# A change to a kernel

A Trainium2 kernel in Tile. Each change is traced through the code before it is run; then its result is given, and at the end why.

## The inputs

From the reference program:

~~~python
D_MODEL = 1024
BATCH = 1
SEQ = 1024
DEPTH = 1
CTX_LEN = 256
GRID_W = 64
HEAD_DIM = 128
N_HEADS_GDN = 4
N_HEADS_RET = 4
W_GDN = N_HEADS_GDN * HEAD_DIM
W_RET = N_HEADS_RET * HEAD_DIM
MIX_WIDTH = W_GDN + W_RET
IN_COLS = 4 * W_GDN + 4 * N_HEADS_GDN + 4 * W_RET
CONV_K = 5
CHUNK = 64
D_FF = ((8 * D_MODEL + 3 * 256 - 1) // (3 * 256)) * 256
ROPE_THETA = 10000.0
ROPE_SEQ_PAIRS = 16
ROPE_ROW_PAIRS = 24
ROPE_COL_PAIRS = 24
HALF = HEAD_DIM // 2
NORM_EPS = 1e-6
HEAD_DIM_2 = 64
ROPE_BASE = 10000.0
EPS = 1e-6
BLK = 128
A_HEADS = 8
A_KV_HEADS = 2
WINDOW = 128
SSM_HEADS = 16
SSM_HEADDIM = 64
SSM_INNER = SSM_HEADS * SSM_HEADDIM
SSM_GROUPS = 2
SSM_STATE = 128
SSM_CONV = 3
SSM_CHUNK = 128
SSM_BC = SSM_GROUPS * SSM_STATE
SSM_XBC = SSM_INNER + 2 * SSM_BC
C_HEADS = 8
C_KV_HEADS = 2
D_FF_2 = 2816
FFN_CONV = 3
A_Q_W = A_HEADS * HEAD_DIM_2
A_KV_W = A_KV_HEADS * HEAD_DIM_2
C_Q_W = C_HEADS * HEAD_DIM_2
C_KV_W = C_KV_HEADS * HEAD_DIM_2
def setup_inputs(seed=0):
    out = dict(first_inputs(seed))
    for name, value in second_inputs(seed + 1).items():
        if name != "x":
            out[name + "_2"] = value
    return out
def setup_inputs(seed=0):
    import zlib
    import numpy as np
    out = dict(_drawn_inputs(seed))
    spreads = {}
    factors = {'gdn_norm_g': 3.543,
     'ret_norm_g': 3.171,
     'ctx_2': 5.016,
     'norm1_2': 4.718,
     'norm2_2': 3.719,
     'a_sink_2': 8.0,
     'ssm_conv_b_2': 8.0,
     'ssm_D_2': 8.0,
     'ssm_norm_2': 7.468,
     'c_q_norm_2': 8.0,
     'c_k_norm_2': 8.0,
     'ffn_conv_b_2': 8.0}
    for name, (base, spread) in spreads.items():
        noise = np.random.default_rng([zlib.crc32(name.encode()), seed]).standard_normal(out[name].shape)
        drawn = base * np.exp(spread * noise) if base else spread * noise
        out[name] = jnp.asarray(drawn.astype(out[name].dtype))
    for name, factor in factors.items():
        out[name] = (out[name] * factor).astype(out[name].dtype)
    return out
~~~

## The kernel

This version passes the check below. Parts that the changes do not touch are left out, as marked.

~~~python
import itertools
from contextlib import ExitStack
import numpy as np
import concourse.bass as bass
import concourse.bacc as bacc
import concourse.tile as tile
from concourse import mybir
from concourse.bass_utils import run_bass_kernel_spmd
F32 = mybir.dt.float32
F32R = mybir.dt.float32r
BF16 = mybir.dt.bfloat16
I32 = mybir.dt.int32
# ... lines 13 to 15 left out
PSUM = bass.MemoryType.PSUM
DRAM = bass.MemoryType.DRAM
P = 128
DM = 1024
KT = DM // P
L = 1024
LC = 256
T = L + LC
NCH = T // P
# ... lines 25 to 35 left out
        self.parts, self.at, self.n = [], {}, 0
    def add(self, name, a):
        a = np.ascontiguousarray(a, dtype=np.float32).reshape(P, -1)
        self.at[name] = (self.n, self.n + a.shape[1])
# ... lines 40 to 112 left out
    return np.ascontiguousarray(t.reshape(2, 8, P, 2, 32).transpose(2, 0, 1, 3, 4), dtype=np.float32)
# ... lines 114 to 155 left out
class Kern:
    def __init__(self, nc, tc, ctx, ins, out, pat, cat, tap=None):
        self.nc, self.tc, self.ctx, self.d, self.out = nc, tc, ctx, ins, out
        self.pat, self.cat, self.taps = pat, cat, tap or {}
        self.pools = {}
        self.bufs = {}
        self.uid = 0
    def pool(self, name, bufs=1, ctx=None, **kw):
        p = (ctx or self.ctx).enter_context(self.tc.tile_pool(name=name, bufs=bufs, reuse_waits="tile", **kw))
        self.pools[name] = p
        return p
    def t(self, pool, shape, tag, dt=F32, bufs=None):
        self.uid += 1
        bufs = self.bufs.get((pool, tag), bufs)
        kw = {} if bufs is None else {"bufs": bufs}
        return self.pools[pool].tile(list(shape), dt, name=f"{tag}_{self.uid}", tag=tag, **kw)
    def tap(self, name, ap):
        if name in self.taps:
            self.nc.sync.dma_start(self.taps[name], ap)
    def pc(self, name):
        a, b = self.pat[name]
        return self.par[:, a:b]
# ... lines 178 to 187 left out
        for _ in range(3):
# ... lines 189 to 213 left out
        nc.scalar.activation(t, x, AF.Tanh, scale=0.5)
        nc.vector.scalar_tensor_tensor(out=out, in0=t, scalar=1.0, in1=x, op0=ALU.add, op1=ALU.mult)
        nc.vector.tensor_scalar(out=out, in0=out, scalar1=0.5, scalar2=None, op0=ALU.mult)
    def weight(self, dram, pool="w", tag="", split=0, into=None):
        nc = self.nc
        r = self.t("w", (P, KT, P), "wr")
        hi, lo = into or (self.t(pool, (P, KT, P), n + tag, F32R) for n in ("wh", "wl"))
        nc.sync.dma_start(r.rearrange("p (m k) c -> p m k c", m=split) if split else r, dram)
        nc.scalar.copy(hi, r)
        nc.vector.tensor_sub(lo, r, hi)
        return hi, lo
    def gemm(self, w, act, n, nk=KT, tag="g"):
        hi, lo = w
        ps = self.t("psum", (P, 512), tag)
        i, last = 0, 3 * nk - 1
        for a, b in ((hi, act[0]), (hi, act[1]), (lo, act[0])):
            for k in range(nk):
                self.nc.tensor.matmul(ps[:, :n], a[:, k], b[:, k], start=i == 0, stop=i == last)
                i += 1
        return ps[:, :n]
    def adaln_head(self, dram, sc, bias, out):
        nc = self.nc
        ps = self.t("psum", (P, 512), "md")
        for m0 in (0, 4, 8, 12):
# ... lines 238 to 247 left out
            for j in range(2):
# ... lines 249 to 253 left out
                for i, m in enumerate(mv):
                    at = 2 * (m0 + m) + j
# ... lines 256 to 265 left out
        ps = self.t("psum", (P, 512), tag)
# ... lines 267 to 275 left out
        ps = self.t("psum", (P, 512), tag)
# ... lines 277 to 280 left out
    def normalise(self, x, n):
        r = self.norm_rows(x, n)
        R = self.rows_bcast(r, n // P)
# ... lines 284 to 292 left out
    def split(self, hi, lo, src):
        self.nc.scalar.copy(hi, src)
        self.nc.vector.tensor_sub(lo, src, hi)
# ... lines 296 to 305 left out
    def H(self):
        return self.t("H", (P, KT, 512), "H", F32R)
    def block1_mixer(self):
# ... lines 309 to 318 left out
        self.mod2 = self.t("const", (P, 32), "mod2")
        self.mod2h = self.t("const", (P, 16, 2), "mod2h")
        ada = self.t("const", (P, 16, 2), "ada1")
        gs = self.t("const", (P, KT, 2), "gs1")
# ... lines 323 to 346 left out
        with ExitStack() as s1:
# ... lines 348 to 353 left out
            A, K, B = self.gdn_gemm, self.gdn_keys, self.gdn_blocks
# ... lines 355 to 401 left out
    def dram(self, name, shape):
        return self.t("dram", shape, name)
    def ab_part(self, act, n, out):
        ps = self.t("psum", (P, 512), "g")
# ... lines 406 to 418 left out
    def rope(self, out, ps, tab, n, scale=1.0):
# ... lines 420 to 445 left out
    def gates(self):
# ... lines 447 to 450 left out
        ps = self.t("psum", (P, 512), "mb")
# ... lines 452 to 454 left out
        pv = ps[:, :160].rearrange("p (c x d h) -> p x d h c", c=NCH, x=2, d=2)
# ... lines 456 to 466 left out
        A = self.t("small", (P, 8), "g_A")
# ... lines 468 to 470 left out
        ps = self.t("psum", (P, 512), "mb")
# ... lines 472 to 489 left out
        ps = self.t("psum", (P, 512), "mb")
# ... lines 491 to 499 left out
        for j, dst in ((1, self.k_d[h]), (2, self.v_d[h]), (0, self.q_d[h]), (3, self.z_d[h])):
# ... lines 501 to 521 left out
        acc = self.t("mix", (P, T + 2), "acc")[:, 0:L]
# ... lines 523 to 527 left out
    def slot(self, n=T, tag="s"):
# ... lines 529 to 543 left out
    def decay(self, h, d, c0, m, rows_first, tag="s"):
# ... lines 545 to 549 left out
        for c in range(n):
            nc.scalar.activation(ch(s, c), ch(s, c), AF.Exp, bias=self.gcol(self.g_nG if rows_first else self.g_G, h, d, c0 + c),
                                 scale=1.0 if rows_first else -1.0)
# ... lines 553 to 592 left out
        ps = self.t("psum", (P, 512), "mb")
# ... lines 594 to 622 left out
    def spill(self, dst, h, j, src, c0=0):
        n = src.shape[1] // P
        self.nc.sync.dma_start(dst[c0:c0 + n, :, h, j].rearrange("c p t -> p c t"), c3(src))
    def gdn_blocks(self, h):
# ... lines 627 to 642 left out
        for j in range(31):
            n = 31 - j
            tp = self.t("mix", (P, 256), "subst")
# ... lines 646 to 653 left out
    def gdn_inverse(self, h):
# ... lines 655 to 657 left out
        for b, m in self.banks():
            for d in range(2):
                n = m * P
                D, DT = self.bd
                for q in range(4):
                    r = slice(32 * q, 32 * q + 32)
                    sl = slice(16 * d + b, 16 * d + b + m)
                    nc.scalar.copy(D[r, :m, r], Dc.rearrange("p (m c) -> p m c", c=32)[r, sl])
                    nc.scalar.copy(DT[r, :m, r], DTc.rearrange("p (m c) -> p m c", c=32)[r, sl])
                def mm(lhs, rhs):
# ... lines 668 to 694 left out
    def gdn_step(self, i, cs, S):
# ... lines 696 to 719 left out
        for d, c in dirs:
            pv = bank("mb")
# ... lines 722 to 821 left out
    def ret_states(self, h):
# ... lines 823 to 832 left out
        for j, (src, dst) in enumerate(((kfm, ktm), (vfm, vtm))):
# ... lines 834 to 836 left out
        R = []
        for d in range(2):
# ... lines 839 to 842 left out
            for i in range(NCH - 1):
# ... lines 844 to 848 left out
                dst = ch(sta, nx - 2) if nx >= 2 else self.t("ret", (P, P), "R")
# ... lines 850 to 856 left out
    def ret_out(self, h):
# ... lines 858 to 898 left out
        nc.vector.tensor_tensor(out=c3(o), in0=c3(o), in1=mu.unsqueeze(2).to_broadcast([P, 8, P]), op=ALU.subtract)
        self.head_out(o, 4 + h, self.rng, z, "r")
    def ret_consts(self):
# ... lines 902 to 904 left out
        nc.vector.tensor_scalar(out=t, in0=self.pc("ret_decay_logit"), scalar1=-1.0, scalar2=None, op0=ALU.mult)
# ... lines 906 to 908 left out
        nc.scalar.activation(gc, lg, AF.Exp, scale=float(P))
        ze = self.t("small", (P, 8), "r_ze")
        for e in range(8):
            nc.scalar.activation(ze[:, e:e + 1], self.cc("colf" if e < 4 else "colb"), AF.Exp, scale=lg[:, e:e + 1])
# ... lines 913 to 915 left out
        nc.vector.tensor_scalar(out=self.gng, in0=self.pc("gdn_norm_g"), scalar1=0.5, scalar2=None, op0=ALU.mult)
        nc.vector.tensor_scalar(out=self.rng, in0=self.pc("ret_norm_g"), scalar1=0.5, scalar2=None, op0=ALU.mult)
    def block_diagonals(self):
        self.bd = []
        for j in range(2):
            b = self.t("mix", (P, 4, P), f"bd{j}")
            self.nc.gpsimd.memset(b, 0.0)
            self.bd.append(b)
    def load_half(self, drams):
        hi, lo = (self.t("H", (P, 4, L), "H", F32R) for _ in range(2))
        for t in range(4):
            r = self.t("w", (P, KT, P), "wr").rearrange("p a b -> p (a b)")
            self.nc.sync.dma_start(r, drams[t])
            self.split(hi[:, t], lo[:, t], r)
        return hi, lo
    def add_to_x(self, ps, g, f, m):
        x = self.xt[f][:, m]
        self.nc.vector.scalar_tensor_tensor(out=x, in0=ps, scalar=g[:, m:m + 1], in1=x, op0=ALU.mult, op1=ALU.add)
    def project_halves(self, ys, w, g, after):
        with ExitStack() as s:
            self.pool("wo", ctx=s)
            for h, y in enumerate(ys):
                load = lambda q: self.weight(w[2 * q:2 * q + 2, :, 4 * h:4 * h + 4].rearrange("m p k c -> p m k c"), split=2,
                                             **({} if h == 0 else {"pool": "wo", "tag": str(q)}))
                act = [tuple(a[:, :, f * 512:f * 512 + 512] for a in y) for f in range(2)]
                mm = lambda ws, m, f: self.add_to_x(self.gemm(tuple(a[:, 4 * (m % 2):4 * (m % 2) + 4] for a in ws), act[f], 512, nk=4), g, f, m)
                if h == 0:
                    for m in range(8):
                        if m % 2 == 0:
                            ws = load(m // 2)
                        for f in range(2):
                            mm(ws, m, f)
                else:
                    ws = [load(q) for q in range(4)]
                    for f in range(2):
                        for m in range(8):
                            mm(ws[m // 2], m, f)
                        after(f)
    def block1_rest(self):
        nc = self.nc
        self.nrm = ExitStack()
        self.nrm_pool(self.nrm, side="right")
        gs = self.t("small", (P, KT), "gs_ffn")
        g2 = self.t("small", (P, KT), "g2_ffn")
        nc.vector.scalar_tensor_tensor(out=gs, in0=self.mod1[:, 16:24], scalar=1.0, in1=self.pc("norm_ffn_g"), op0=ALU.add, op1=ALU.mult)
        hs = []
        self.project_halves(self.yh, self.d["w_out"], self.mod1[:, 0:8], lambda f: hs.append(self.norm_mod(self.xt[f], gs, self.mod1[:, 8:16])))
        for f in range(2):
            self.tap(f"xmid{f}", self.xt[f])
        with ExitStack() as s3:
            self.ffn_pool(s3)
            self.boundary_consts()
            self.ffn(hs, g2, lambda m: self.d["w_ffn_in"][m], lambda m: self.d["w_ffn_in"][NF + m], self.d["w_ffn_out"], None,
                     self.boundary, self.ffn1_extra(g2))
            self.ctx2_scan()
    def ffn1_extra(self, g2):
        yield from self.adaln_dve("ada_tail", self.sc1, "ada_b", 16, range(24, 32), self.mod1, "ffn")
        self.nc.vector.tensor_scalar(out=g2, in0=self.mod1[:, 24:32], scalar1=0.5, scalar2=None, op0=ALU.mult)
        yield from self.adaln_dve("mod_head", self.sc2, "b_mod_2", 0, range(16), self.mod2h, "ffn")
        yield from self.ctx2_norm()
        yield from self.adaln_dve("mod_tail", self.sc2[:, :, 0], "b_mod_2", 16, range(32), self.mod2, "ffn")
# ... lines 977 to 990 stand in the diff
        self.mean_eps(ms, ps[:, 0:4])
        self.rsqrt(r, ms, 4)
        return self.apply_norm(x, self.rows_bcast(r, 4), gs, sh)
    def apply_norm(self, x, R, gs, sh):
        nc = self.nc
        hi, lo = self.H(), self.H()
        for k in range(KT):
            t = self.t("nrm", (P, 512), "nt")
            nc.vector.tensor_tensor(out=t, in0=x[:, k], in1=R, op=ALU.mult)
            nc.scalar.activation(t, t, AF.Identity, bias=sh[:, k:k + 1], scale=gs[:, k:k + 1])
            self.split(hi[:, k], lo[:, k], t)
        return hi, lo
    def ffn(self, hs, g2, w_gate, w_up, w_down, conv, after, extra=()):
        nc = self.nc
        extra = iter(extra)
        groups, at = [], 0
        for n in (4, 4, 4, 4, 2, 4):
            groups.append(range(at, at + n))
            at += n
        for g in groups:
            hid = {m: tuple(self.t("ffn", (P, 2, 512), n, F32R) for n in ("hh", "hl")) for m in g}
            def one(m, fs):
                wg = self.weight(w_gate(m))
                ts = self.ffn_gate(m, [self.gemm(wg, hs[f], 512) for f in fs], conv)
                wu = self.weight(w_up(m))
                for f, t in zip(fs, ts):
                    ps = self.gemm(wu, hs[f], 512)
                    nc.vector.tensor_tensor(out=t, in0=t, in1=ps, op=ALU.mult)
                    self.split(hid[m][0][:, f], hid[m][1][:, f], t)
            first = [] if conv or g is not groups[0] else [g[0], g[1]]
            for f in range(2):
                for m in first:
                    one(m, (f,))
            for m in g:
                if m not in first:
                    one(m, (0, 1))
                for _ in range(2):
                    next(extra, None)
# ... lines 1029 to 1031 left out
            ws = {}
            def out(f, m):
                (wh, wl), o = ws[m // per], (m % per) * n
                ps = self.t("psum", (P, 512), "g")
                i = 0
                for wt, j in ((wh, 0), (wh, 1), (wl, 0)):
# ... lines 1038 to 1040 left out
                nc.vector.scalar_tensor_tensor(out=self.xt[f][:, m], in0=ps, scalar=g2[:, m:m + 1], in1=self.xt[f][:, m],
                                               op0=ALU.mult, op1=ALU.add)
            load = lambda q, **kw: self.weight(w_down[q * per:(q + 1) * per, :, g[0]:g[0] + n].rearrange("m p k c -> p m k c"), split=per, **kw)
            if last:
                own = self.t("H", (P, 4, KT, P), "H", F32R)
                for q in range(8 // per):
                    ws[q] = load(q, into=(own[:, 2 * q], own[:, 2 * q + 1]) if q < 2 else None)
                for f in range(2):
                    for m in range(8):
                        out(f, m)
                    after(f)
            else:
                for q in range(8 // per):
                    ws[q] = load(q)
                    next(extra, None)
# ... lines 1056 to 1058 left out
            if g is groups[-2]:
                for _ in extra:
                    pass
    def ffn_gate(self, m, pss, conv):
        nc = self.nc
        if conv:
            raw = self.t("ffn", (P, L + 2), "craw", bufs=1)
            acc = self.t("ffn", (P, L), "cacc", bufs=2)
            for at in (0, L + 1):
# ... lines 1068 to 1077 left out
        ts = []
        for ps in pss:
# ... lines 1080 to 1097 left out
        ps = self.t("psum", (P, 512), "mb")
# ... lines 1099 to 1107 left out
    def ctx2_norm(self):
        nc = self.nc
        self.hc2_d = [self.t("dram", (P, KT, LC), n) for n in ("hc2h", "hc2l")]
        gs = self.t("small", (P, KT), "gs_c2")
        nc.vector.scalar_tensor_tensor(out=gs, in0=self.mod2h[:, 8:16, 1], scalar=1.0, in1=self.pc("norm1_2"), op0=ALU.add, op1=ALU.mult)
        ps = self.t("psum", (P, 512), "md")
# ... lines 1114 to 1127 left out
        R = self.rows_bcast(r, 2)
# ... lines 1129 to 1143 left out
        self.hT, self.br1 = [], []
    def boundary(self, f):
# ... lines 1146 to 1150 left out
        ps = self.sumsq(self.xt[f], self.fg2)
        ms, m2, r1, r2 = (self.t("small", (P, 4), f"b{n}{f}") for n in ("ms", "m2", "r1", "r2"))
# ... lines 1153 to 1161 left out
    def ctx2_scan(self):
# ... lines 1163 to 1165 left out
        for n, d in zip(("hh", "hl"), self.hc2_d):
            hs = [self.t("ffn", (P, 4, LC), n, F32R) for _ in range(2)]
# ... lines 1168 to 1170 left out
        for t in range(10):
            hi, lo = self.weight(self.d["w2_xbc"][t])
# ... lines 1173 to 1181 left out
    def store_x1(self):
        nc = self.nc
        fg = self.pc("final_g")
        for f in range(2):
            R = self.rows_bcast(self.br1[f], 4)
# ... lines 1187 to 1194 left out
    def wide(self, j):
        hi = self.t("pw", (P, KT, 256), "Wh", F32R)
        lo = self.t("pw", (P, KT, 256), "Wl", F32R)
# ... lines 1198 to 1204 left out
        ps = self.t("psum", (P, 512), "g")[:, :256]
# ... lines 1206 to 1251 left out
        for at in range(0, n * 64, 256):
# ... lines 1253 to 1331 left out
    def proj2_ssm(self):
        nc = self.nc
        self.xs_d = self.dram("xs", (NCH, P, DM))
        self.bt_d = self.dram("bt", (NCH, P, 256))
        self.bf_d = self.dram("bf", (8, P, 2, P))
        self.cf_d = self.dram("cf", (8, P, 2, P))
        n = T + 1
        late = []
        for t in range(12):
            w = self.weight(self.d["w2_xbc"][t])
            raw = self.t("xb", (P, T + 3), "xraw", bufs=1)
            acc = self.t("xb", (P, T + 2), "xacc", bufs=2)
            for at in (0, LC + 1, T + 2):
                nc.gpsimd.memset(raw[:, at:at + 1], 0.0)
            if t < 10:
                nc.sync.dma_start(raw[:, 1:1 + LC], self.xc_d[t])
            else:
                nc.gpsimd.memset(raw[:, 1:1 + LC], 0.0)
            for f in range(2):
                nc.scalar.copy(raw[:, LC + 2 + f * 512:LC + 2 + f * 512 + 512], self.gemm(w, self.hT[f], 512))
                yield
                if f == 0 and late:
                    late.pop()()
            cw = self.pc("conv_w_2")[:, 3 * t:3 * t + 3]
            nc.scalar.activation(acc[:, 0:n], raw[:, 0:n], AF.Identity, bias=self.pc("conv_b_2")[:, t:t + 1], scale=cw[:, 0:1])
            for i in (1, 2):
                nc.vector.scalar_tensor_tensor(out=acc[:, 0:n], in0=raw[:, i:i + n], scalar=cw[:, i:i + 1], in1=acc[:, 0:n], op0=ALU.mult, op1=ALU.add)
            nc.scalar.activation(raw[:, 0:n], acc[:, 0:n], AF.Tanh, scale=0.5)
            nc.vector.scalar_tensor_tensor(out=acc[:, 0:n], in0=raw[:, 0:n], scalar=1.0, in1=acc[:, 0:n], op0=ALU.add, op1=ALU.mult)
            def store(t=t, acc=acc):
                lat = acc[:, LC + 1:T + 1]
                if t >= 8:
                    dst = (self.bf_d if t < 10 else self.cf_d)[:, :, t % 2]
                    nc.sync.dma_start(dst.rearrange("c p t -> p c t"), c3(lat))
                if t >= 10:
                    return
                tm = self.t("xb", (P, T), "xtm", bufs=1)
                self.transposes(acc[:, 0:LC], 2, lambda b, m, ps: nc.scalar.mul(tm[:, 0:LC], ps, 0.5), tag="tp")
                self.transposes(lat, 8, lambda b, m, ps: nc.scalar.mul(tm[:, (2 + b) * P:(2 + b + m) * P], ps, 0.5), tag="tp")
                dst = self.xs_d[:, :, t * P:(t + 1) * P] if t < 8 else self.bt_d[:, :, (t - 8) * P:(t - 7) * P]
                nc.sync.dma_start(dst.rearrange("c p t -> p c t"), c3(tm))
            late.append(store)
        late.pop()()
    def proj2_dt(self):
        nc = self.nc
        wd = self.t("pd", (P, KT, 64), "wdt", F32R)
        wr = self.t("pd", (P, KT, 32), "wdtr")
# ... lines 1379 to 1382 left out
        for at, n, act in ((0, LC, self.hc2), (LC, 512, self.hT[0]), (LC + 512, 512, self.hT[1])):
# ... lines 1384 to 1388 left out
        ps = self.t("psum", (P, 512), "md")
# ... lines 1390 to 1398 left out
        A = self.t("small", (P, 32), "s_A")
# ... lines 1400 to 1417 left out
        self.ar_d = self.dram("ar", (8, 32, P))
# ... lines 1419 to 1426 left out
    def by_head(self, out, x, a, n=16):
        v = lambda y: y.rearrange("p (h d) -> p h d", d=64)
        self.nc.vector.tensor_tensor(out=v(out), in0=v(x), in1=a.unsqueeze(2).to_broadcast([P, n, 64]), op=ALU.mult)
    def attention(self, x, sink):
        nc = self.nc
        win = x == "A"
        self.y_d2[x] = self.dram("yt" + x, (2, 64, 8, L))
        rden_d = self.rd_d[x] = self.dram("rd" + x, (8, L))
        nm = self.t("at", (P, 64), "nm" + x, bufs=1)
        d1 = self.t("at", (P, 64), "d1" + x, bufs=1)
        d2 = self.t("at", (P, 64), "d2" + x, bufs=1)
        for kv in range(2):
            K = self.t("at", (P, 2, T), "K", F32R)
            V = self.t("at", (P, NCH, P), "V", F32R)
            nc.sync.dma_start(K.bitcast(F32), self.k_d2[x][kv])
            nc.sync.dma_start(V.bitcast(F32), self.v_d2[x][kv])
            for b in range(8):
                q = self.t("at", (P, 4, P), "q", F32R)
                nc.sync.dma_start(q.bitcast(F32), self.q_d2[x][b][:, 4 * kv:4 * kv + 4])
                lo, hi = (max(b - 1, 0) * P, min(b + 2, 8) * P) if win else (0, L)
                n = hi - lo
                masks = []
                if win and b > 0:
                    masks.append((0, self.posUb))
                if win and b < 7:
                    masks.append((n - P, self.posLb))
                for p in range(2):
                    h0 = kv * 4 + 2 * p
                    cols = lambda a, j, m=1: a.rearrange("p (h b) -> p h b", b=8)[:, h0 + j:h0 + j + m, b]
                    s2 = self.t("psum", (P, 2, LC), "s2")
                    s1 = []
                    for j in range(2):
                        for i in range(2):
                            nc.tensor.matmul(s2[:, j], q[:, 2 * p + j], K[:, i, 0:LC], start=i == 0, stop=i == 1)
                    for j in range(2):
                        if j == 0 or not win:
                            bank = self.t("psum", (P, L), "s1")
                        s1.append(bank[:, 512 * j:512 * j + n] if win else bank)
                        t = s1[j]
                        for at0 in range(0, n, 512):
                            m = min(512, n - at0)
                            for i in range(2):
                                nc.tensor.matmul(t[:, at0:at0 + m], q[:, 2 * p + j], K[:, i, LC + lo + at0:LC + lo + at0 + m],
                                                 start=i == 0, stop=i == 1 and not masks)
                        for i, (a, mk) in enumerate(masks):
                            nc.tensor.matmul(t[:, a:a + P], self.identb, mk, start=False, stop=i == len(masks) - 1)
                    mn = self.t("at", (P, 4), "mn")
                    nc.vector.tensor_reduce(out=mn[:, 0:2], in_=s2, axis=AX, op=ALU.min)
                    if sink is not None:
                        nc.vector.tensor_tensor(out=mn[:, 0:2], in0=mn[:, 0:2], in1=sink[:, h0:h0 + 2], op=ALU.min)
                    Ps = []
                    for j in range(2):
                        nc.vector.tensor_reduce(out=mn[:, 2 + j:3 + j], in_=s1[j], axis=AX, op=ALU.min)
                        nc.vector.tensor_tensor(out=cols(nm, j), in0=mn[:, j:j + 1], in1=mn[:, 2 + j:3 + j], op=ALU.min)
                        pt = self.t("at", (P, T), "P")
                        nc.scalar.activation(pt[:, 0:LC], s2[:, j], AF.Exp, bias=cols(nm, j), scale=-1.0, accum_out=cols(d1, j))
                        nc.scalar.activation(pt[:, LC:LC + n], s1[j], AF.Exp, bias=cols(nm, j), scale=-1.0, accum_out=cols(d2, j))
                        Ps.append(pt)
                    yield
                    nk = 2 + n // P
                    pts = []
                    for k in range(0, nk, 2):
                        m = min(2, nk - k)
                        tp = self.t("psum", (P, 512), "tp")
                        for e in range(m):
                            for j in range(2):
                                nc.tensor.transpose(ch(tp, 2 * e + j), ch(Ps[j], k + e), self.cc("ident"))
# ... lines 1494 to 1500 stand in the diff
                            nc.tensor.matmul(pv, vk, e[:, 256 * (k % 2):256 * (k % 2) + 256], start=k + i == 0, stop=k == nk - 1 and i == 1)
                    o = self.t("at", (P, 2, P), "o")
                    nc.scalar.copy(o, pv.rearrange("p (h t) -> p h t", t=P))
                    nc.sync.dma_start(self.y_d2[x].rearrange("e p h t -> (e p) h t")[:, h0:h0 + 2, b * P:(b + 1) * P], o)
                    yield
        nc.vector.tensor_add(d1, d1, d2)
        if sink is not None:
            v = lambda a: a.rearrange("p (h b) -> p h b", b=8)
            nc.vector.tensor_tensor(out=v(nm), in0=v(nm), in1=sink.unsqueeze(2).to_broadcast([P, 8, 8]), op=ALU.subtract)
            nc.scalar.activation(nm, nm, AF.Exp)
            nc.vector.tensor_add(d1, d1, nm)
        nc.vector.reciprocal(d1, d1)
        ps = self.t("psum", (P, 512), "tp")
        nc.tensor.transpose(ps[:64, :P], d1, self.cc("ident"))
        rt = self.t("at", (64, P), "rdT", bufs=1)
        nc.scalar.copy(rt, ps[:64, :P])
        nc.sync.dma_start(rden_d.rearrange("h (b t) -> (h b) t", t=P), rt)
    def ssm_states(self):
        nc = self.nc
        self.hin_d = self.dram("hin", (2, 8, P, DM))
        order = ([*range(NCH)], [1, 0] + [*range(NCH - 1, 1, -1)])
        h = [None, None]
        for i in range(NCH - 1):
            for d in range(2):
                c = order[d][i]
                nx = order[d][i + 1]
                x = self.t("s1", (P, DM), "x", bufs=4)
                B = self.t("s1", (P, 256), "B", bufs=4)
# ... lines 1529 to 1531 left out
                hn = self.t("s1", (P, DM), f"h{d}", bufs=3)
                if h[d] is not None:
                    self.by_head(hn, h[d], self.scol(self.s_cd, c, d))
                for g in range(2):
                    ps = self.t("psum", (P, 512), "mb" if d else "md")
                    s = slice(512 * g, 512 * g + 512)
# ... lines 1538 to 1545 left out
    def ssm_out(self):
        nc = self.nc
        self.yb_d = self.dram("yb", (8, P, L))
        for c in range(8):
            x = self.t("s2", (P, DM), "x", bufs=2)
            z = self.t("s2", (P, DM), "z", bufs=2)
            bf = self.t("s2", (P, 2, P), "bf", bufs=2)
            cf = self.t("s2", (P, 2, P), "cf", bufs=2)
# ... lines 1554 to 1556 left out
            hin = [self.t("s2", (P, DM), f"hi{d}", bufs=1) for d in range(2)]
# ... lines 1558 to 1563 left out
            cbs = self.t("s2", (P, 2, P), "cbs", bufs=2)
            nc.scalar.mul(cbs, cb[:, :256].rearrange("p (g t) -> p g t", g=2), 0.25)
            M, xd = [], []
            for d in range(2):
                m = self.t("s2", (P, 16, P), "M", bufs=3)
                nc.sync.dma_start(m.rearrange("p h t -> p (h t)"), self.ar_d[c:c + 1, 16 * d:16 * d + 16].rearrange("c h t -> c (h t)").to_broadcast([P, 2048]))
                nc.vector.tensor_tensor(out=m, in0=m, in1=self.cc("negL" if d else "negU").unsqueeze(1).to_broadcast([P, 16, P]), op=ALU.add)
# ... lines 1571 to 1573 left out
                for g in range(2):
                    nc.vector.tensor_tensor(out=m[:, 8 * g:8 * g + 8], in0=m[:, 8 * g:8 * g + 8], in1=cbs[:, g:g + 1].to_broadcast([P, 8, P]), op=ALU.mult)
                M.append(m)
                t = self.t("s2", (P, DM), f"xd{d}", bufs=2)
                self.by_head(t, x, self.scol(self.s_dt, c + 2, d))
                xd.append(t)
            self.by_head(x, x, self.pc("ssm_D_2"))
            for g in range(2):
                s = slice(512 * g, 512 * g + 512)
                for d in range(2):
                    po = self.t("psum", (P, 512), "r")
                    nc.tensor.matmul(po, cf[:, g], hin[d][:, s], start=True, stop=True)
                    t = self.t("s2", (P, 512), "yo", bufs=2)
# ... lines 1587 to 1593 left out
            nc.vector.tensor_mul(x, x, z)
            ss = self.t("small", (P, 1), "yss", bufs=2)
            r = self.t("small", (P, 1), "ysr", bufs=2)
            nc.scalar.activation(z, x, AF.Square, accum_out=ss)
            nc.vector.tensor_scalar(out=ss, in0=ss, scalar1=1.0 / DM, scalar2=4e-6, op0=ALU.mult, op1=ALU.add)
            self.rsqrt(r, ss, 1)
            nc.scalar.mul(x, x, r[:, 0:1])
            y = self.t("s2", (P, 8, P), "yT", bufs=2)
            self.transposes(x, 8, lambda b, m, ps: nc.scalar.copy(y[:, b:b + m], c3(ps)))
            nc.sync.dma_start(self.yb_d[:, :, c * P:(c + 1) * P].rearrange("k p t -> p k t"), y)
    def gates2(self):
        nc = self.nc
# ... lines 1606 to 1673 stand in the diff
        col = lambda a, k, j: a[:, k, j:j + 1] if n > 1 else a[:, k:k + 1]
        for m in mts:
            r = self.t(rpool, (P, KT, P), "wr" if rpool == "w" else "mvr")
            nc.sync.dma_start(r, self.d[dram][m])
            ps = self.t("psum", (P, 512), "r")
            for j in range(n):
                acc = self.t("small", (P, P), "mv", bufs=2)
                nc.vector.tensor_scalar(out=acc, in0=r[:, 0], scalar1=col(sc, 0, j), scalar2=None, op0=ALU.mult)
                for k in range(1, KT):
                    nc.vector.scalar_tensor_tensor(out=acc, in0=r[:, k], scalar=col(sc, k, j), in1=acc, op0=ALU.mult, op1=ALU.add)
                nc.tensor.matmul(ps[:, j:j + 1], acc, self.cc("ones")[:, 0:1], start=True, stop=True)
            nc.vector.tensor_scalar(out=out[:, m] if n > 1 else out[:, m:m + 1], in0=ps[:, 0:n],
                                    scalar1=self.pc(bias)[:, b0 + m:b0 + m + 1], scalar2=None, op0=ALU.add)
            yield
    def block2_consts(self):
        nc = self.nc
        self.nsink = self.t("const", (P, 8), "nsink")
        nc.vector.tensor_scalar(out=self.nsink, in0=self.pc("a_sink_2"), scalar1=-1.0, scalar2=None, op0=ALU.mult)
        self.y_d2, self.rd_d = {}, {}
    def psum_pool(self, ctx):
        self.pool("psum", space=PSUM, ctx=ctx)
        self.bufs.update({("psum", "g"): 2, ("psum", "mb"): 2, ("psum", "md"): 2, ("psum", "r"): 2})
    def block2_proj(self):
        nc = self.nc
        self.sdpool = ExitStack()
        self.pool("sd", ctx=self.sdpool)
        with ExitStack() as s0:
            self.pool("hcp", ctx=s0)
            with ExitStack() as s:
                self.pool("pw", ctx=s)
                self.bufs.update({("pw", "Wh"): 2, ("pw", "Wl"): 2})
                self.Wkv = [self.wide(j) for j in range(2)]
                self.hc2 = [self.t("hcp", (P, KT, LC), n, F32R) for n in ("hch", "hcl")]
                for a, d in zip(self.hc2, self.hc2_d):
                    nc.sync.dma_start(a.bitcast(F32), d)
                self.store_x1()
                self.nrm.close()
                self.xpool.close()
                self.pool("pj", ctx=s)
                self.bufs.update({("pj", "kvr"): 3, ("pj", "ru"): 2})
                self.proj2_attention()
                self.proj2_z()
            with ExitStack() as s:
                self.pool("pd", ctx=s)
                self.proj2_dt()
# ... lines 1719 to 1760 stand in the diff
            self.xt = [self.t("xp", (P, KT, 512), f"x{f}") for f in range(2)]
# ... lines 1762 to 1774 stand in the diff
                self.ffn_pool(s3)
                self.bufs.update({("ffn", "hh"): 5, ("ffn", "hl"): 5})
                self.ffn(hs, g2, lambda m: self.d["ffn_w_gate_2"][m], lambda m: self.d["ffn_w_up_2"][m], self.d["ffn_w_down_2"], True, self.final)
    def final(self, f):
        nc = self.nc
        g = self.pc("final_norm_2")
        self.tap(f"x2ffn{f}", self.xt[f])
        ps = self.sumsq(self.xt[f])
        ms, r = (self.t("small", (P, 4), f"f{n}{f}") for n in ("ms", "r"))
        self.mean_eps(ms, ps[:, 0:4])
        self.rsqrt(r, ms, 4)
        R = self.rows_bcast(r, 4)
        for k in range(KT):
            t = self.t("nrm", (P, 512), "nt")
            nc.vector.scalar_tensor_tensor(out=t, in0=self.xt[f][:, k], scalar=g[:, k:k + 1], in1=R, op0=ALU.mult, op1=ALU.mult)
            nc.sync.dma_start(self.out[k, :, f * 512:f * 512 + 512], t)
    def run(self):
        self.begin()
        self.block2_consts()
        with ExitStack() as st:
            self.psum_pool(st)
            with ExitStack() as s:
                self.pool("small", ctx=s)
# ... lines 1798 to 1802 left out
def kernel(**inputs):
    i = {n: np.asarray(a) for n, a in inputs.items()}
    arrays = layout(i)
    nc = bacc.Bacc("TRN2", target_bir_lowering=False, num_devices=1)
    ins = {n: nc.dram_tensor("in_" + n, a.shape, F32, kind="ExternalInput").ap() for n, a in arrays.items()}
    out = nc.dram_tensor("out", (KT, P, L), F32, kind="ExternalOutput").ap()
    with tile.TileContext(nc, schedule_with_timeline_sim=True) as tc:
        with ExitStack() as ctx:
            Kern(nc, tc, ctx, ins, out, params(i).at, constants().at).run()
    nc.finalize()
    r = run_bass_kernel_spmd(nc, [{"in_" + n: a for n, a in arrays.items()}], core_ids=[0])
    y = r.results[0]["out"]
    return np.ascontiguousarray(y.reshape(DM, L).T).reshape(1, L, DM)
~~~

## The check

Each version is built for the chip and then run in the instruction-level simulator with its race detector on. The run must end, and the outputs must be finite and agree with the reference within bounds. A version can fail by a data race, a semaphore race, a deadlock, NaN or inf, wrong values, a read of memory that it has not written, or a refusal by the build. The simulator fills memory that was never written with NaN and refuses most reads of bytes that still belong to an earlier tile. Tile gives a tile its slot at its first write; tiles of one tag take their slots in the order in which the code first writes them, while other ready work may be reordered; a deadlock over slots is found when the kernel is built. The race detector takes semaphore waits and drains, with what follows from them, as order. Queue order serves between TensorE's matmuls and transposes, except in the row-tile case below; on another engine it does not order a compute instruction's write after an earlier compute instruction's read, whatever the distance. It also counts as data races, when nothing orders them, two engines on one PSUM bank and 32-partition quadrant, reads included; two matmuls from different row tiles of one tiling mode into one bank and quadrant; and two Pool instructions in which different Q7 cores both read or both write the same 16 partitions, the cores being counted from each operand's start partition. A wait on an engine's compute instruction covers its earlier compute instructions. Most reads of SBUF or PSUM bytes last written under another tensor's name are refused, padding included.

## Change 1, to the kernel above

~~~diff
--- before.py
+++ after.py
@@ -977,14 +977,6 @@
     def ffn_pool(self, ctx):
         self.pool("ffn", ctx=ctx)
         self.bufs.update({("ffn", "hh"): 6, ("ffn", "hl"): 6, ("ffn", "ft"): 3})
-    def project(self, y, w, g, after):
-        with ExitStack() as s3:
-            self.pool("wo", ctx=s3)
-            ws = [self.weight(w[m], pool="wo", tag=str(m)) for m in range(8)]
-            for f in range(2):
-                for m in range(8):
-                    self.add_to_x(self.gemm(ws[m], y[f], 512), g, f, m)
-                after(f)
     def norm_mod(self, x, gs, sh):
         ps = self.sumsq(x)
         ms, r = (self.t("small", (P, 4), f"nm{n}", bufs=2) for n in ("ms", "r"))
@@ -1494,7 +1486,7 @@
                         hi_, lo_ = (self.t("at", (P, 512), e, F32R) for e in ("Ph", "Pl"))
                         self.split(hi_[:, :256 * m], lo_[:, :256 * m], tp[:, :256 * m])
                         pts.append((hi_, lo_))
-                    pv = self.t("psum", (P, 512), "g")[:, :256]
+                    pv = self.t("psum", (P, 512), "pv" if win else "g")[:, :256]
                     for k in range(nk):
                         vk = V[:, k if k < 2 else k + lo // P]
                         for i, e in enumerate(pts[k // 2]):
@@ -1606,68 +1598,67 @@
         self.g_d = self.dram("gt", (24, P, L))
         for m in range(24):
             w = self.weight(self.d["w2_gates"][m])
-            t = self.t("gt", (P, L), "gt", bufs=2)
             for f in range(2):
-                nc.scalar.activation(t[:, f * 512:f * 512 + 512], self.gemm(w, self.hT[f], 512), AF.Tanh, scale=0.5)
-            nc.sync.dma_start(self.g_d[m], t)
-    def load_heads(self, x):
-        nc = self.nc
-        hi, lo = (self.t("H", (P, 4, L), "H", F32R) for _ in range(2))
-        for t in range(4):
-            a, b, r = (self.t("mg", (P, L), n, bufs=2) for n in ("ya", "yb", "yr"))
-            for e in range(2):
-                s = slice(64 * e, 64 * e + 64)
-                nc.sync.dma_start(a[s], self.y_d2[x][0, :, 2 * t + e])
-                nc.sync.dma_start(b[s], self.y_d2[x][1, :, 2 * t + e])
-                nc.sync.dma_start(r[s], self.rd_d[x][2 * t + e:2 * t + e + 1].to_broadcast([64, L]))
-            nc.vector.tensor_add(a, a, b)
-            nc.vector.tensor_mul(a, a, r)
-            self.split(hi[:, t], lo[:, t], a)
+                t = self.t("gt", (P, 512), "gt", bufs=2)
+                nc.scalar.activation(t, self.gemm(w, self.hT[f], 512), AF.Tanh, scale=0.5)
+                nc.sync.dma_start(self.g_d[m][:, f * 512:f * 512 + 512], t)
+                yield
+    def merge2_attention(self):
+        nc = self.nc
+        self.mac_d = [self.dram(f"mac{f}", (8, P, 512)) for f in range(2)]
+        for f in range(2):
+            sl = slice(f * 512, f * 512 + 512)
+            hi, lo = self.H(), self.H()
+            for i, x in enumerate("AC"):
+                for t in range(4):
+                    a, b, r = (self.t("ma", (P, 512), n) for n in ("ya", "yb", "yr"))
+                    for e in range(2):
+                        s = slice(64 * e, 64 * e + 64)
+                        nc.sync.dma_start(a[s], self.y_d2[x][0, :, 2 * t + e, sl])
+                        nc.sync.dma_start(b[s], self.y_d2[x][1, :, 2 * t + e, sl])
+                        nc.sync.dma_start(r[s], self.rd_d[x][2 * t + e:2 * t + e + 1, sl].to_broadcast([64, 512]))
+                    nc.vector.tensor_add(a, a, b)
+                    nc.vector.tensor_mul(a, a, r)
+                    self.split(hi[:, 4 * i + t], lo[:, 4 * i + t], a)
+            for m2 in range(0, 8, 2):
+                ws = [self.weight(self.d[n][m2:m2 + 2].rearrange("m p k c -> p m k c"), split=2) for n in ("w_oa_2", "w_oc_2")]
+                for j in range(2):
+                    m, k = m2 + j, slice(4 * j, 4 * j + 4)
+                    ts = []
+                    for i, x in enumerate((0, 2)):
+                        g = self.t("ma", (P, 512), f"g{i}", bufs=2)
+                        nc.sync.dma_start(g, self.g_d[8 * x + m][:, sl])
+                        y = slice(4 * i, 4 * i + 4)
+                        ps = self.gemm((ws[i][0][:, k], ws[i][1][:, k]), (hi[:, y], lo[:, y]), 512, nk=4)
+                        nc.vector.scalar_tensor_tensor(out=g, in0=g, scalar=1.0, in1=ps, op0=ALU.add, op1=ALU.mult)
+                        ts.append(g)
+                    nc.vector.tensor_add(ts[0], ts[0], ts[1])
+                    nc.sync.dma_start(self.mac_d[f][m], ts[0])
+                    yield
+    def load_scan(self, f):
+        nc = self.nc
+        sl = slice(f * 512, f * 512 + 512)
+        g = self.pc("ssm_norm_2")
+        y = self.H(), self.H()
+        for t in range(8):
+            r = self.t("mg", (P, 512), "ybr", bufs=2)
+            nc.sync.dma_start(r, self.yb_d[t][:, sl])
+            nc.scalar.mul(y[0][:, t], r, g[:, t:t + 1])
+            nc.vector.scalar_tensor_tensor(out=y[1][:, t], in0=r, scalar=g[:, t:t + 1], in1=y[0][:, t].bitcast(F32), op0=ALU.mult, op1=ALU.subtract)
+        return y
+    def merge2_scan(self, f, y):
+        nc = self.nc
+        sl = slice(f * 512, f * 512 + 512)
+        hi, lo = self.H(), self.H()
+        for m in range(8):
+            t, a = (self.t("mg", (P, 512), n, bufs=3) for n in ("gl", "ac"))
+            nc.sync.dma_start(t, self.g_d[8 + m][:, sl])
+            nc.sync.dma_start(a, self.mac_d[f][m])
+            ps = self.gemm(self.weight(self.d["w_ob_2"][m]), y, 512)
+            nc.vector.scalar_tensor_tensor(out=t, in0=t, scalar=1.0, in1=ps, op0=ALU.add, op1=ALU.mult)
+            nc.vector.tensor_add(t, t, a)
+            self.split(hi[:, m], lo[:, m], t)
         return hi, lo
-    def branch(self, x, m, f, ps, first):
-        nc = self.nc
-        s = slice(f * 512, f * 512 + 512)
-        g = self.t("mg", (P, 512), "gl", bufs=3)
-        nc.sync.dma_start(g, self.g_d[8 * x + m][:, s])
-        dst = self.macc[f][:, m]
-        if first:
-            nc.vector.scalar_tensor_tensor(out=dst, in0=g, scalar=1.0, in1=ps, op0=ALU.add, op1=ALU.mult)
-        else:
-            nc.vector.scalar_tensor_tensor(out=g, in0=g, scalar=1.0, in1=ps, op0=ALU.add, op1=ALU.mult)
-            nc.vector.tensor_add(dst, dst, g)
-    def merge2(self):
-        nc = self.nc
-        self.macc = [self.t("mg", (P, KT, 512), f"m{f}") for f in range(2)]
-        ys = [self.load_heads(x) for x in "AC"]
-        g = self.pc("ssm_norm_2")
-        def load_b(f, hi, lo):
-            for t in range(8):
-                r = self.t("mg", (P, 512), "ybr", bufs=2)
-                nc.sync.dma_start(r, self.yb_d[t][:, f * 512:f * 512 + 512])
-                nc.scalar.mul(hi[:, t], r, g[:, t:t + 1])
-                nc.vector.scalar_tensor_tensor(out=lo[:, t], in0=r, scalar=g[:, t:t + 1], in1=hi[:, t].bitcast(F32), op0=ALU.mult, op1=ALU.subtract)
-            return hi, lo
-        yb = [load_b(0, *(self.t("mg", (P, KT, 512), n, F32R) for n in ("ybh", "ybl")))]
-        for x, y, n in ((0, ys[0], "w_oa_2"), (2, ys[1], "w_oc_2")):
-            for m2 in range(0, 8, 2):
-                wh, wl = self.weight(self.d[n][m2:m2 + 2].rearrange("m p k c -> p m k c"), split=2)
-                for j in range(2):
-                    k = slice(4 * j, 4 * j + 4)
-                    for f in range(2):
-                        s = slice(f * 512, f * 512 + 512)
-                        ps = self.gemm((wh[:, k], wl[:, k]), (y[0][:, :, s], y[1][:, :, s]), 512, nk=4)
-                        self.branch(x, m2 + j, f, ps, x == 0)
-        yb.append(load_b(1, self.H(), self.H()))
-        out = []
-        for f in range(2):
-            for m in range(8):
-                self.branch(1, m, f, self.gemm(self.weight(self.d["w_ob_2"][m]), yb[f], 512), False)
-        for f in range(2):
-            hi, lo = self.H(), self.H()
-            for m in range(8):
-                self.split(hi[:, m], lo[:, m], self.macc[f][:, m])
-            out.append((hi, lo))
-        return out
     def adaln_dve(self, dram, sc, bias, b0, mts, out, rpool):
         nc = self.nc
         n = sc.shape[2] if len(sc.shape) == 3 else 1
@@ -1719,42 +1710,39 @@
     def block2_mixer(self):
         nc = self.nc
         with ExitStack() as s0:
+            self.pool("gt", ctx=s0)
             with ExitStack() as s:
-                self.pool("psum", space=PSUM, ctx=s)
-                self.bufs.update({("psum", "s1"): 2, ("psum", "s2"): 1, ("psum", "tp"): 2, ("psum", "g"): 1})
                 self.pool("at", ctx=s)
-                self.bufs.update({("at", "K"): 1, ("at", "V"): 1, ("at", "q"): 3, ("at", "P"): 5, ("at", "Ph"): 7, ("at", "Pl"): 7,
+                self.bufs.update({("at", "K"): 1, ("at", "V"): 1, ("at", "q"): 2, ("at", "P"): 5, ("at", "Ph"): 7, ("at", "Pl"): 7,
                                   ("at", "o"): 2, ("at", "mn"): 3})
                 self.identb, self.posUb, self.posLb = (self.t("at", (P, P), n, BF16, 1) for n in ("identb", "posUb", "posLb"))
                 nc.scalar.copy(self.identb, self.cc("ident"))
                 for t, n in ((self.posUb, "negU"), (self.posLb, "negL")):
                     nc.scalar.mul(t, self.cc(n), -1.0)
                 self.pool("xb", ctx=s)
-                fill = self.proj2_ssm()
-                for i, _ in enumerate(itertools.chain(self.attention("A", self.nsink), self.attention("C", None))):
-                    if i % 4 == 1:
-                        next(fill, None)
-                for _ in fill:
-                    pass
+                fill = itertools.chain(self.proj2_ssm(), self.gates2(), self.merge2_attention())
+                for x, sink, bufs in (("A", self.nsink, {"s1": 1, "s2": 2, "tp": 2, "pv": 1, "g": 1}), ("C", None, {"s1": 2, "s2": 1, "tp": 2, "g": 1})):
+                    with ExitStack() as sp:
+                        self.pool("psum", space=PSUM, ctx=sp)
+                        self.bufs.update({("psum", n): b for n, b in bufs.items()})
+                        for i, _ in enumerate(self.attention(x, sink)):
+                            if x == "A" and i % 2 == 0:
+                                next(fill)
             self.psum_pool(s0)
-            self.pool("gt", ctx=s0)
+            self.pool("ma", ctx=s0)
             with ExitStack() as s:
                 self.pool("s1", ctx=s)
                 self.ssm_states()
             with ExitStack() as s:
                 self.pool("s2", ctx=s)
                 self.ssm_out()
-            self.gates2()
+            for _ in fill:
+                pass
         self.sdpool.close()
         with ExitStack() as s:
             self.psum_pool(s)
-            with ExitStack() as s1:
-                self.pool("mg", ctx=s1)
-                m = self.merge2()
-            for f in range(2):
-                self.tap(f"mm{f}", m[f][0].bitcast(F32))
-            self.block2_rest(m)
-    def block2_rest(self, m):
+            self.block2_rest()
+    def block2_rest(self):
         nc = self.nc
         with ExitStack() as s2:
             self.pool("xp", ctx=s2)
@@ -1762,13 +1750,23 @@
             for f in range(2):
                 nc.sync.dma_start(self.xt[f], self.x1_d[f])
             self.nrm_pool(s2)
-            self.bufs[("nrm", "acc")] = 1
             g1, gs, g2 = (self.t("small", (P, KT), n) for n in ("g1_2", "gs_ffn2", "g2_ffn2"))
             nc.vector.tensor_scalar(out=g1, in0=self.mod2[:, 0:8], scalar1=0.5, scalar2=None, op0=ALU.mult)
             nc.vector.scalar_tensor_tensor(out=gs, in0=self.mod2[:, 16:24], scalar=1.0, in1=self.pc("norm2_2"), op0=ALU.add, op1=ALU.mult)
             nc.vector.tensor_scalar(out=g2, in0=self.mod2[:, 24:32], scalar1=0.5, scalar2=None, op0=ALU.mult)
             hs = []
-            self.project(m, self.d["w_out_2"], g1, lambda f: hs.append(self.norm_mod(self.xt[f], gs, self.mod2[:, 8:16])))
+            with ExitStack() as s3:
+                self.pool("mg", ctx=s3)
+                def project(f, y):
+                    for m in range(8):
+                        self.add_to_x(self.gemm(self.weight(self.d["w_out_2"][m]), y, 512), g1, f, m)
+                y = self.merge2_scan(0, self.load_scan(0))
+                yb = self.load_scan(1)
+                project(0, y)
+                y = self.merge2_scan(1, yb)
+                hs.append(self.norm_mod(self.xt[0], gs, self.mod2[:, 8:16]))
+                project(1, y)
+                hs.append(self.norm_mod(self.xt[1], gs, self.mod2[:, 8:16]))
             for f in range(2):
                 self.tap(f"x2mid{f}", self.xt[f])
             with ExitStack() as s3:
~~~

### Trace

1. The diff, in order.
   - `project` is removed, and with it the "wo" tags 0 to 7.
   - `pv` in `attention` takes PSUM tag "pv" when `win`, else "g".
   - `gates2` becomes a generator, with "gt" tiles halved to (P, 512).
   - `load_heads`, `branch` and `merge2` go. `merge2_attention` (pool "ma", tag "H", DRAM `mac0`/`mac1`), `load_scan` and `merge2_scan` (pool "mg", tag "H") replace them.
   - `block2_mixer` opens "gt" early, sets q to 2 buffers, opens one PSUM pool per attention, chains three fillers and opens "ma".
   - `block2_rest` drops the `("nrm","acc")` override and interleaves scan, merge, projection and norm.

2. PSUM totals. A tile (P, L) in fp32 is 4 KiB, two banks; (P, 2, 256) is one bank.
   - For A, `{"s1": 1, "s2": 2, "tp": 2, "pv": 1, "g": 1}` gives 2+2+2+1+1 = 8.
   - For C, `{"s1": 2, "s2": 1, "tp": 2, "g": 1}` gives 4+1+2+1 = 8.
   - The Trainium skill's PSUM page gives 8 banks per partition, so both fit exactly. Each pool closes before the next opens, and C never asks for "pv". `psum_pool` later sets g, mb, md and r to 2 each, again 8.

3. Is one s1 slot enough for A? With `win`, `if j == 0 or not win` allocates once per p. j=0 writes columns 0..n and j=1 writes 512..512+n, with n at most 384, so the two accumulation groups sit in different banks and one group's `start` does not clear the other's bits. Both `Exp` reads of s1 come before the first yield, so the next p's tile waits only on earlier instructions. No circular wait arises.

4. How far does the filler run? `attention` yields 2·8·2·2 = 64 times, and `i % 2 == 0` gives 32 calls of `next(fill)`. `proj2_ssm` yields 24 times.
   - Call 1 issues t=0, f=0.
   - Call 25 finishes t=11, runs the last `late.pop()()`, and enters `gates2` at m=0, f=0.
   - Call 32 stops after m=3, f=1.
   The chain holds 24+48+16 = 88 yields, so the bare `next(fill)` cannot raise StopIteration.

5. Can a suspended generator hold a tile of a pool that closes? "xb" tiles belong only to `proj2_ssm`, which has ended by call 25. At call 32 `gates2` has issued both gemms for m=3, their Tanh reads and the DMA from "gt". The A PSUM pool closes with its "g" tile already read. "gt" lives in `s0` and stays open across the later resumption, and weight m=4 is not requested until after `ssm_out`. The suspicion closes.

6. Do fillers and attention cross on one slot? The filler runs right after a first yield, between the Exp calls and the transposes. It takes "g" and "tp"; no unfinished "tp" or "pv" tile is held there. The separate "pv" tag leaves "g" to the filler. A "g" tile is freed by its own `scalar.copy` or Tanh. A's tail transpose comes after the last yield, inside `sp`.

7. Does `merge2_attention` start early? Its first line runs only once `gates2` is exhausted, in `for _ in fill`, after both attentions and after "ma" is opened. So `y_d2` and `rd_d` for A and C and all 24 rows of `g_d` are written before their reads are issued. Tile derives the waits for these DRAM tiles.

8. Indices. `y_d2[x][0, :, 2 * t + e, sl]` is (64, 512) into `a[s]`, t 0..3, e 0..1, covering eight heads. A fills `hi[:, 0..3]`, C fills 4..7, and `y = slice(4*i, 4*i+4)` selects the same. Gate rows `8*x+m` are 0..7 for x=0 and 16..23 for x=2; `merge2_scan` uses `8+m`. That is the removed `branch` numbering. Weights use `k = slice(4*j, 4*j+4)` with nk=4, as `split=2` packs them. The sum a·(1+tanh) is still taken over A, C, then B, and `g1` still carries 0.5.

9. "w" slots: `ws` keeps two weights live at once. Does "w" have two? In the last `ffn` group n=4, the split of 8 k-rows requires per=2, so four loads are made; two go to `own` and two stay in "w" through both f. At least two slots therefore exist. The next m2 loads wait only on gemms already issued.

10. "H" slots. At least four exist, since `hT` holds four tiles. Name them a, b, c, d.
    - `merge2_attention` f=0 takes a, b and f=1 takes c, d, after `gates2` has finished with `hT`.
    - `load_scan(0)` takes a, b after the f=0 gemms; `merge2_scan(0)` takes c, d after the f=1 gemms.
    - `load_scan(1)` takes a, b. Their readers are the gemms of `merge2_scan(0)`, coded earlier.
    - `merge2_scan(1)` takes c, d, last read by `project(0, y)`, coded earlier.
    - `norm_mod(xt[0])` takes a, b after `merge2_scan(1)`; `norm_mod(xt[1])` takes c, d after `project(1, y)`.
    First writes follow that order, and each wait points backwards. There is no deadlock.

11. "ma" and "mg". ya, yb and yr have one slot each; the next t's DMA waits for the add, multiply and split. g0 and g1 have two. `mac_d[f][m]` is stored for each m 0..7 and f 0..1 before `merge2_scan` loads it. Both 64-partition halves of a, b and r are loaded before full-width use.

12. Operand legality. The new `scalar_tensor_tensor` reads one SBUF and one PSUM input on VectorE, which the Trainium skill's PSUM page allows (at most one tensor from PSUM). SBUF pairs all start at partition 0. No GpSimd instruction touches PSUM, and no DMA does.

13. Space. During attention the "gt" pool adds 4 KiB and q gives back 2 KiB. During `ssm_out`, "gt" falls from 8 to 4 KiB and "ma" adds 3·2 + 2·2·2 = 14 KiB, a net 10 KiB. The printed "s2" tags sum to about 82 KiB, so 100 KiB with the new pools; the "at" and "xb" tags in the same place total near 97 KiB. The phases are comparable, but left-out tiles prevent a total. "mg" is 16 KiB and replaces `wo` of 64 KiB. Dropping the "acc" override may add a buffer beside the FFN; its size is in left-out lines.

14. Weighing. No wrong index, unwritten read or slot cycle follows from the printed lines. The riskiest new access is the reuse of "H" across scan, merge and norm; the placement of `project(0, y)` before `merge2_scan(1, yb)` closes it. The remaining doubt is a build refusal over space. The forecast is a pass.

Verdict before the run: it passes the check (chance of passing: 80 in 100).

### Result

The version passed the check.

## Why change 1 passed

A near version deadlocked:

~~~text
DeadlockException: Deadlock detected!
Tile gl_5187_29126 (needed by I-29128, InstDMACopy from kernel.py::1651) is waiting for a slot of tag 'gl' of pool 'mg' (bufs=3); all of that tag's slots are held by gl_5169_29009, gl_5175_29048, gl_5181_29087.
Tile H_5167_29007 (needed by I-29046, InstTensorCopy from kernel.py::294) is waiting for a slot of tag 'H' of pool 'H' (bufs=4); all of that tag's slots are held by H_5107_28659, H_5108_28660, H_5157_28973, H_5158_28974.
Tile ac_5206_29244 (needed by I-29246, InstDMACopy from kernel.py::1652) is waiting for a slot of tag 'ac' of pool 'mg' (bufs=3); all of that tag's slots are held by ac_5188_29127, ac_5194_29166, ac_5200_29205.
[cut]
~~~

From that version to this one:

~~~diff
--- before.py
+++ after.py
@@ -1636,5 +1636,5 @@
                     nc.sync.dma_start(self.mac_d[f][m], ts[0])
                     yield
-    def merge2_scan(self, f):
+    def load_scan(self, f):
         nc = self.nc
         sl = slice(f * 512, f * 512 + 512)
@@ -1646,4 +1646,8 @@
             nc.scalar.mul(y[0][:, t], r, g[:, t:t + 1])
             nc.vector.scalar_tensor_tensor(out=y[1][:, t], in0=r, scalar=g[:, t:t + 1], in1=y[0][:, t].bitcast(F32), op0=ALU.mult, op1=ALU.subtract)
+        return y
+    def merge2_scan(self, f, y):
+        nc = self.nc
+        sl = slice(f * 512, f * 512 + 512)
         hi, lo = self.H(), self.H()
         for m in range(8):
@@ -1754,9 +1758,14 @@
             with ExitStack() as s3:
                 self.pool("mg", ctx=s3)
-                ys = [self.merge2_scan(f) for f in range(2)]
-                for f in range(2):
+                def project(f, y):
                     for m in range(8):
-                        self.add_to_x(self.gemm(self.weight(self.d["w_out_2"][m]), ys[f], 512), g1, f, m)
-                    hs.append(self.norm_mod(self.xt[f], gs, self.mod2[:, 8:16]))
+                        self.add_to_x(self.gemm(self.weight(self.d["w_out_2"][m]), y, 512), g1, f, m)
+                y = self.merge2_scan(0, self.load_scan(0))
+                yb = self.load_scan(1)
+                project(0, y)
+                y = self.merge2_scan(1, yb)
+                hs.append(self.norm_mod(self.xt[0], gs, self.mod2[:, 8:16]))
+                project(1, y)
+                hs.append(self.norm_mod(self.xt[1], gs, self.mod2[:, 8:16]))
             for f in range(2):
                 self.tap(f"x2mid{f}", self.xt[f])
~~~

The easiest place to break is the "H" tag, whose four slots the message prints as `bufs=4`. Two pairs fit, and each scan merge needs one pair to read and one to write.

The near version ran `ys = [self.merge2_scan(f) for f in range(2)]` before any projection. Counting tiles in code order, H_5107/H_5108 are the outputs of the first scan, H_5157/H_5158 the inputs of the second, and H_5167 the output of the second. H_5107's remaining readers are the projection gemms, coded after all eight m of the second scan.

Without H_5167 the `self.split` of m=0 cannot run. The three "gl" slots stay held, so gl_5187 waits. Later gemms that share the weight and PSUM tags, likely the links, stay behind: each tag's tiles are first written in code order. The projection that would free H_5107 is never reached.

The passing version writes `project(0, y)` before `y = self.merge2_scan(1, yb)`, so that output pair waits only on earlier gemms. `load_scan(1)` can precede the projection because its pair was last read in `merge2_scan(0, ...)`. Likewise `norm_mod(self.xt[0], ...)` comes after `merge2_scan(1, yb)`, which frees the pair `yb` occupied.

The deciding rule is slot assignment in code order per tag, stated by the check; the message, which prints the held slots, agrees with it.

On a chip. No chip run of this version is shown, and a pass in the simulator leaves that open.

The trace in hindsight. Step 10 decided it: it traced the four H slots through scan, projection and norm, and step 14 named `project(0, y)` as the protecting line. The message confirms its inferred slot count.

The recounts agree: 8 banks in both attentions, 64 yields and 32 filler calls, 88 filler yields, 14 KiB for "ma", 82 KiB for "s2".

Step 9 inferred per=2, whose line is left out, and step 10 inferred at least four H slots from `hT`, whose filling is not printed. Step 13 could not form a total, and the size of the "acc" buffer was unknown. The passing build settles the space doubt and the slot doubt.

To carry over. When a two-half pipeline shares a tag with only enough slots for one input pair and one output pair, list each tile's last reader and check that it is coded before the first write of the tile that reuses its slot. Include the other tags through which that reader must pass in code order.
